# A change to a kernel

A Trainium2 kernel in raw Bass. Each change is traced through the code before it is run; then its result is given, and at the end why.

## The inputs

From the reference program:

~~~python
D_MODEL = 1024
BATCH = 1
SEQ = 1024
DEPTH = 2
DEC_BATCH = 1
DEC_SEQ = 256
PAST_LEN = 128
N_EVEN = (DEPTH + 1) // 2
N_ODD = DEPTH // 2
D_FF = 4 * D_MODEL
EPS = 1e-6
GDN_HEADS = 4
GDN_DK = 128
GDN_DV = 128
GDN_CONV = 5
GDN_CHUNK = 64
GDN_W = GDN_HEADS * GDN_DV
GDN_COLS = 4 * GDN_W + 4 * GDN_HEADS
RWKV_HEADS = 8
RWKV_N = 64
RWKV_W = RWKV_HEADS * RWKV_N
RWKV_DECAY_LORA = 64
RWKV_AAA_LORA = 64
RWKV_GATE_LORA = 128
RWKV_LN_EPS = 64e-5
RWKV_COLS = 3 * RWKV_W + 2 * RWKV_DECAY_LORA + 2 * RWKV_AAA_LORA + RWKV_GATE_LORA
P_EVEN = GDN_COLS + RWKV_COLS
MLA_HEADS = 8
MLA_Q_LORA = 256
MLA_KV_LORA = 128
MLA_NOPE = 128
MLA_ROPE = 64
MLA_V = 128
ROPE_BASE = 10000.0
Q_BLOCK = 128
P_ODD = MLA_Q_LORA + MLA_KV_LORA + MLA_ROPE
kernel_name = 'hybrid_gdn_rwkv7_mla_encoder'
~~~

The reference program's inputs, by name, type and shape:

~~~text
x_prompt: float32 [1, 1024, 1024]
x_sample: float32 [1, 256, 1024]
norm_mix_pre: float32 [2, 1024]
norm_mix_post: float32 [2, 1024]
norm_ffn_pre: float32 [2, 1024]
norm_ffn_post: float32 [2, 1024]
w_ff1: float32 [2, 1024, 4096]
w_ff2: float32 [2, 4096, 1024]
w_in_even: float32 [1, 1024, 3984]
w_out_even: float32 [1, 1024, 1024]
gdn_conv: float32 [1, 5, 1536]
gdn_A_log: float32 [1, 2, 4]
gdn_dt_bias: float32 [1, 2, 4]
gdn_o_norm: float32 [1, 128]
rwkv_mu: float32 [1, 2, 1920]
rwkv_w0: float32 [1, 2, 512]
rwkv_w2: float32 [1, 2, 64, 512]
rwkv_a0: float32 [1, 2, 512]
rwkv_a2: float32 [1, 2, 64, 512]
rwkv_g2: float32 [1, 128, 512]
rwkv_k_k: float32 [1, 512]
rwkv_k_a: float32 [1, 512]
rwkv_r_k: float32 [1, 8, 64]
rwkv_ln_g: float32 [1, 512]
rwkv_ln_b: float32 [1, 512]
w_in_odd: float32 [1, 1024, 448]
mla_q_norm: float32 [1, 256]
mla_w_q_b: float32 [1, 256, 1536]
mla_kv_norm: float32 [1, 128]
mla_w_kv_b: float32 [1, 128, 2048]
w_out_odd: float32 [1, 1024, 1024]
~~~

## The kernel

This version passes the check below. Parts that the changes do not touch are left out, as marked.

~~~python
import math
from contextlib import ExitStack
import numpy as np
import concourse.bass as bass
from concourse import mybir
F32 = mybir.dt.float32
F32R = mybir.dt.float32r
I32 = mybir.dt.int32
ACT = mybir.ActivationFunctionType
ALU = mybir.AluOpType
AX = mybir.AxisListType
P = 128
# ... lines 13 to 35 left out
LEVELS = 7
# ... lines 37 to 45 left out
        self.eng, self.sem, self.i, self.per, self.before, self.n = eng, sem, i, per, before, 0
# ... lines 47 to 73 left out
def residual_norm(nc, E, x_src, x_dst, hT, ident, gain_rows, X, g_post, g_pre, up=None, columns=None, rows_stored=None):
# ... lines 75 to 86 left out
    ps = [E.stack.enter_context(nc.psum_tensor(f"{E.tag}_ps{j}", [P, KB, P], F32)) for j in range(2)]
# ... lines 88 to 104 left out
    with nc.Block() as block:
# ... lines 106 to 176 left out
        def _(pool):
            if mixed:
                for t in range(TILES):
                    pool.wait_ge(loaded[t % AHEAD], 16 * (t // AHEAD) + 16)
                    pool.wait_ge(mix_scaled, t + 1)
                    pool.tensor_tensor(x_new(t), X[:, t, :], x_old[t % AHEAD][:, :], ALU.add).then_inc(x_updated, 1)
# ... lines 183 to 279 left out
def in_projections(nc, E, hT, columns, gates, conv_w, mu, o_norm_w, conv_dst, shift_dst, z_dst, ins, after):
    CONV, SHIFT = CONV_BLOCKS // 3, RWKV_BLOCKS // 3
    TURNS = CONV + SHIFT
    LAST = TURNS - 1
# ... lines 284 to 297 left out
    bank = E.banks(8)
# ... lines 299 to 304 left out
    z_loaded, o_norm_loaded, z_w_high, z_w_low, z_product, z_silu, z_done, ab_done = (
        E.sem(n) for n in ("z_loaded", "o_norm_loaded", "z_w_high", "z_w_low", "z_product", "z_silu", "z_done", "ab_done"))
    CREDIT = 3
    with nc.Block() as block:
# ... lines 309 to 381 left out
        def _(pe):
# ... lines 383 to 392 left out
            for t in range(TILES):
                if t == 0:
                    pe.wait_ge(copied, 9 * LAST + 2 + CREDIT)
# ... lines 396 to 400 left out
                for half in range(2):
# ... lines 402 to 405 left out
                    last.then_inc(z_product, 1)
# ... lines 407 to 421 left out
        def _(act):
# ... lines 423 to 450 left out
            turn(LAST, False, False)
            for t in range(TILES):
                act.wait_ge(z_product, 2 * t + 1)
# ... lines 454 to 456 left out
                act.wait_ge(z_product, 2 * t + 2)
                act.activation(z[t % 2][:, H:GW], bank[2 * (t % 4) + 1][:, 0:REST], ACT.Silu).then_inc(z_silu, 1)
        @block.vector
        def _(dve):
# ... lines 461 to 467 left out
            link(dve.tensor_tensor(shift_tap[:, :, 1], raw_tap[:, :, 0], raw_tap[:, :, 1], ALU.add))
            link(dve.tensor_scalar(shift_tap[:, :, 1], shift_tap[:, :, 1], -1.0, 1.0, ALU.mult, ALU.add))
            link(dve.tensor_copy(shift_tap[:, :, 0], raw_tap[:, :, 0]))
            link(dve.tensor_copy(shift_tap[:, :, 2], raw_tap[:, :, 1]))
            def mix(i, turn, tap, n_taps, link):
                reach = n_taps // 2
                for j in range(3):
# ... lines 475 to 478 left out
                    for u in range(n_taps):
# ... lines 480 to 483 left out
                        elif u < n_taps - 1:
                            link(dve.scalar_tensor_tensor(out, src, c, out, ALU.mult, ALU.add))
                        else:
                            dve.scalar_tensor_tensor(out, src, c, out, ALU.mult, ALU.add).then_inc(taps_done, 1)
# ... lines 488 to 508 left out
def feed_forward(nc, E, rows, ident, hT, acc, up, gain_rows, g_post, x_src, x_dst, stored_later=None):
    GB = 2
    GROUPS = D_FF // (GB * P)
    NQ = len(PIECES)
# ... lines 513 to 521 left out
    bank = [ups[j // 2][:, j % 2, :] for j in range(4)]
# ... lines 523 to 536 left out
    LAST = GROUPS - 1
    UP = GB * NQ
    DOWN = TILES * 2
    UNITS = [(q, b) for q in range(NQ) for b in range(GB)]
    BEFORE_FIRST = 4
    TURNS = ((4, 5), (6, 7), (8, 9))
# ... lines 543 to 552 left out
    with nc.Block() as block:
# ... lines 554 to 576 left out
        def _(pe):
# ... lines 578 to 590 left out
            def group(i, first, last_group=False):
                pe.wait_ge(w1_low, i + 1)
                for u, (q, b) in enumerate(UNITS):
# ... lines 594 to 623 left out
            group(LAST, False, True)
        @block.scalar
        def _(act):
# ... lines 627 to 629 left out
            def group(i, first, more):
                def high(u):
                    q, b = UNITS[u]
# ... lines 633 to 638 left out
                for u, (q, b) in enumerate(UNITS):
# ... lines 640 to 662 left out
            group(LAST, False, False)
            act.wait_ge(eps_set, 1)
            for t in range(TILES):
                act.wait_ge(added, DOWN * LAST + (2 * t + 2 + 4))
# ... lines 667 to 670 left out
        def _(pool):
# ... lines 672 to 680 left out
            for t in range(TILES):
                pool.wait_ge(x_loaded[t % RING], 16 * (t // RING) + 16)
                pool.wait_ge(mix_scaled, t + 1)
                pool.tensor_tensor(acc[:, t, :], acc[:, t, :], x_old[t % RING], ALU.add).then_inc(x_updated, 1)
        @block.vector
        def _(dve):
# ... lines 687 to 698 left out
            def group(i, first, last_group=False):
                def low(u):
                    q, b = UNITS[u]
# ... lines 702 to 705 left out
                for u, (q, b) in enumerate(UNITS):
# ... lines 707 to 717 left out
                for u in range(DOWN):
# ... lines 719 to 722 left out
                    else:
                        dve.tensor_tensor(a, a, out_of(u), ALU.add).then_inc(added, 1)
# ... lines 725 to 734 left out
            group(LAST, False, True)
            scale(TILES - 1)
            dve.wait_ge(mix_scaled, TILES)
def prepare_tokens(nc, E, ins, ident, eps, gates, rates, conv_fm, shift_fm, fm_both, fm_dir, tm_both, tm_dir, first):
# ... lines 739 to 758 left out
    bank = E.banks(8)
# ... lines 760 to 781 left out
    with nc.Block() as block:
# ... lines 783 to 989 left out
        def _(pool):
# ... lines 991 to 1003 left out
            for n in range(TILES):
# ... lines 1005 to 1017 left out
                link(pool.tensor_tensor(tb[j][:, 4, :], tb[j][:, 4, :], ln_b, ALU.add))
# ... lines 1019 to 1021 left out
        def _(dve):
            dve.memset(eps[:, :], EPS).then_inc(s["setup"], 1)
            dve.wait_ge(s["params"], PARAMS)
            dve.tensor_scalar(one_ka[:, :], k_a[:, :], -1.0, 1.0, ALU.mult, ALU.add).then_inc(s["setup"], 1)
            dve.wait_ge(s["rate_params"], 16 * 6)
            link = Chain(dve, s["rate_chain"])
            link(dve.tensor_tensor(rc[:, :, :], gates[:, :, 0:2 * GH], bcm(dt[:, :], TILES), ALU.add))
# ... lines 1029 to 1032 left out
            link(dve.tensor_tensor(ra[:, :, :], ra[:, :, :], rb[:, :, :], ALU.add))
# ... lines 1034 to 1042 left out
            for n in range(TILES):
# ... lines 1044 to 1049 left out
                for d in range(2):
# ... lines 1051 to 1053 left out
                    dve.tensor_tensor(k_dir, k_dir, k_rest[j][:, :, :], ALU.add).then_inc(s["k_dir"], 1)
                if n >= 2:
                    dve.wait_ge(td_stored[j], 32 * (n // 2))
                for d in range(2):
                    dve.wait_ge(s["w_product"], 2 * n + d + 1)
                    dve.tensor_tensor(td[d][j][:, :], bank[W_BANK[d]][:, :], w0[:, d * RW:(d + 1) * RW], ALU.add).then_inc(s["w_in"], 1)
# ... lines 1060 to 1062 left out
                link(dve.tensor_tensor(rksum[j][:, :, :], fd[0][j][:, 1, :, :], fd[1][j][:, 1, :, :], ALU.add))
# ... lines 1064 to 1084 left out
            link(dve.tensor_tensor(tb[j][:, 4, :], tb[j][:, 4, :], ln_b, ALU.add))
# ... lines 1086 to 1102 left out
def recurrences(nc, E, ins, ident, rates, shift_fm, fm_both, fm_dir, tm_both, tm_dir, out):
    G, GR = 6, 4
# ... lines 1105 to 1110 left out
    LAST = LEVELS - 1
# ... lines 1112 to 1118 left out
    Y = [E.sb(f"Y{j}", [P, GR, P]) for j in range(2)]
# ... lines 1120 to 1125 left out
    fd = [E.sb(f"fd{d}", [P, 2, RB, P]) for d in range(2)]
    tb = [E.sb(f"tb{d}", [P, 3, GW]) for d in range(2)]
    td = [E.sb(f"td{d}", [P, RW]) for d in range(2)]
    AR = [E.sb(f"AR{d}", [P, RB, 2, P]) for d in range(2)]
    BK = [E.sb(f"BK{d}", [P, 2, RW]) for d in range(2)]
    S_g = [E.sb(f"S_g{d}", [P, GH, P]) for d in range(2)]
    S_r = [E.sb(f"S_r{d}", [P, RB, 2, RN]) for d in range(2)]
    rest = [E.sb(f"rest{d}", [P, RB, 2]) for d in range(2)]
    head_cols = E.sb("head_cols", [P, 2])
    e_pos = [E.sb(f"e_pos{d}", [P, RB, EDGES]) for d in range(2)]
    e_neg = [E.sb(f"e_neg{d}", [P, RB, EDGES]) for d in range(2)]
    KD = [E.sb(f"KD{d}", [P, GH, P]) for d in range(2)]
    grow, decay = E.sb("grow", [P, GH, P]), [E.sb(f"decay{d}", [P, GH, P]) for d in range(2)]
    B = [e[:, :, :].rearrange("p h n -> p (h n)")[:, 0:GR * P].rearrange("p (h n) -> p h n", n=P) for e in e_pos]
    BT, KT = [f[:, 0, :, :] for f in fd], [f[:, 1, :, :] for f in fd]
    R = [gNM[:, :, :], gY[:, :, :]] + [NM[g // 2 - 1][:, :, (g % 2) * RN:(g % 2 + 1) * RN] for g in range(2, G)]
    U = [X[g][:, :, 0:width[g]] for g in range(G)]
    first_inverse = [gB[:, :, :], B[0], B[1]]
    inc_cols = [slice(1, EDGES), slice(0, P)]
    exc_cols = [slice(0, P), slice(1, EDGES)]
    start_col, end_col = [0, P], [P, 0]
    both_levels = E.sb("both_levels", [P, LEVELS, P])
    first_level = E.sb("first_level", [P, P])
    incl = [E.sb(f"incl{d}", [P, P]) for d in range(2)]
    excl = [E.sb(f"excl{d}", [P, P]) for d in range(2)]
    outside = [E.sb(f"outside{d}", [P, P]) for d in range(2)]
    sums = [E.sb(f"sums{d}", [P, EDGES]) for d in range(2)]
    keep = [E.sb(f"keep{d}", [P, TILES]) for d in range(2)]
    ones = E.sb("ones", [P, P])
    ps = E.stack.enter_context(nc.psum_tensor(f"{E.tag}_ps", [P, 8, 512], F32))
    RQ = Q - 1
    UNITS = LAST * RQ
    X_UNITS = UNITS - RQ
    SUM_CONSTS, SHIFT_CONSTS, CONSTS, CLEARED = 16 * 3, 16 * 4, 16 * 6, 12
    DVE_TILES = 7
    PER_DVE, DVE_BEFORE = 33, 11
    names = ("sum_consts", "shift_consts", "consts", "cleared", "g_rows", "g_sums", "g_shift", "g_decay", "gram", "gram_used", "w_sums", "w_exp",
# ... lines 1163 to 1169 stand in the diff
    s = {n: E.sem(n) for n in names}
    ar_in = [E.sem(f"ar_in{d}") for d in range(2)]
    dir_in = [E.sem(f"dir_in{d}") for d in range(2)]
    gdn_in = [E.sem(f"gdn_in{d}") for d in range(2)]
    v_in = [E.sem(f"v_in{d}") for d in range(2)]
    def nth(per, i, o, k):
        return per * i + (per * o + k)
    def head_of(half, slot):
        return 4 * half + 2 * (slot % 2) + slot // 2
    def tile(d, i, o=0):
        return i + o if d == 0 else i * -1 + (TILES - 1 - o)
    def heads(ap, n=P):
        return ap.rearrange("p (h n) -> p h n", n=n)
    def pairs_view(b):
        return ps[:, b:b + 2, :].rearrange("p b (h a n) -> p (b h) a n", h=2, a=2)
    def edges_view(b):
        return ps[:, b:b + 2, 0:2 * EDGES].rearrange("p b (h n) -> p b h n", n=EDGES)
    def by_bank(e):
        return e[:, :, :].rearrange("p (b h) n -> p b h n", h=2)
    def pair_slots(b, pair):
        return ps[:, b, 0:4 * RN].rearrange("p (a b n) -> p b a n", a=2, n=RN)[:, pair, :, :]
    def rate(name, d, t):
        return bc(rates[name][d][:, bass.ds(t, 1), :].rearrange("p o h -> p (o h)"), P)
    def unit(u):
        m, q = divmod(u, RQ)
        return m + 1, q + 1
    def in_halves(ap, m):
        return ap.rearrange("p h (a b n) -> p (h a) b n", b=2, n=1 << m)
    def mixed_halves(pair, m, first, h=None):
        n, rows = 1 << m, pair[:, :, :, :]
        at, blocks = (0, GR * P // (2 * n)) if h is None else (h * P, P // (2 * n))
        step = GR * P if first == 0 else -GR * P
        return bass.AP(rows.tensor, rows.offset + first * GR * P + at, [rows.ap[0], [2 * n, blocks], [step + n, 2], [1, n]])
    def x_halves(q, m, h=None):
        return mixed_halves(Xp[q], m, 1, h)
    def xt_halves(q, m):
        return mixed_halves(XTp[q], m, 0)
# ... lines 1207 to 1215 left out
    with nc.Block() as block:
# ... lines 1217 to 1271 left out
        def _(pe):
# ... lines 1273 to 1295 left out
            def gy(i, o, v):
                m = v + 1
                pe.wait_ge(s["g_masked"], nth(LAST, i, o, m))
# ... lines 1299 to 1301 left out
                else:
                    pe.wait_ge(s["gx_joined"], nth(LAST - 1, i, o, v))
                for h in range(GR):
                    last = pe.matmul(ps[:, 1, h * P:(h + 1) * P], gNM[:, h, :], x_halves(0, m, h), start=True, stop=True)
                last.then_inc(s["gy_product"], 1)
            def gz(i, o, v):
                m = v + 1
                pe.wait_ge(s["g_inner_out"], nth(LAST, i, o, m))
                pe.wait_ge(s["gy_out"], nth(LAST, i, o, m))
                if m < LAST:
# ... lines 1312 to 1316 left out
                last.then_inc(s["gzt_product"], 1)
            def turn(i, n, d, src):
                if n > 0:
                    pe.wait_ge(s["turned_out"], 4 * i + n)
                for k in range(RB):
                    last = pe.transpose(ps[:, 0, k * P:(k + 1) * P], src[d][:, k, :], ident[:, :])
                last.then_inc(s["turned"], 1)
            def pairs(b, src, made, d, half):
                for h in range(GR):
                    head = head_of(half, h)
                    base = RN * (head % 2)
                    last = pe.matmul(ps[:, b + h // 2, (h % 2) * 256:(h % 2) * 256 + 256],
                                     src[d][base:base + RN, head // 2, :], AR[d][base:base + RN, head // 2, :, :],
                                     start=True, stop=True)
                last.then_inc(s[made], 1)
            def b_pairs(i, n):
                d, half = B_ORDER[n]
                if n < 2:
                    pe.wait_ge(s["ar_ready"], 2 * i + n + 1)
                else:
                    pe.wait_ge(s["b_masked"], 4 * i + n - 1)
                    pe.wait_ge(s["b_pairs_used"], 4 * i + n - 1)
                pairs(4 + 2 * (n % 2), BT, "b_pairs", d, half)
            def first(i, q):
                pe.wait_ge(s["first_made"], 2 * i + q)
                for h in range(GR):
                    last = pe.transpose(ps[:, 3 - q, h * P:(h + 1) * P], first_inverse[q][:, h, :], ident[:, :])
                last.then_inc(s["first_turned"], 1)
            def y(i, u):
                m, q = unit(u)
                pe.wait_ge(s["masked"], UNITS * i + u + 1)
                if m == 1:
                    pe.wait_ge(s["x_first"], 2 * i + q)
                    pe.wait_ge(s["ones_set"], 4 * i + 4)
                else:
                    pe.wait_ge(s["x_joined"], X_UNITS * i + u - RQ + 1)
                for h in range(GR):
                    last = pe.matmul(ps[:, u % 2, h * P:(h + 1) * P], NM[u % 2][:, h, :], x_halves(q, m, h),
# ... lines 1355 to 1372 stand in the diff
                last.then_inc(s["zt_product"], 1)
            def g_right(i):
                pe.wait_ge(s["k_pairs_used"], 4 * i + 1)
                for d in range(2):
                    for h in range(GR):
                        last = pe.matmul(ps[:, 4 + d, h * P:(h + 1) * P], fb[d][:, 0, h, :], S_g[d][:, h, :],
                                         start=True, stop=True)
                    last.then_inc(s["g_right"], 1)
            def g_solve(i, d):
                pe.wait_ge(s["gxt_joined"], LAST * i + LAST)
                pe.wait_ge(s["g_right_out"], 2 * i + d + 1)
                for h in range(GR):
                    last = pe.matmul(ps[:, 4 + d, h * P:(h + 1) * P], XT[d][:, h, :], R[d][:, h, :], start=True, stop=True)
                last.then_inc(s["g_solved"], 1)
            def g_outs(i, d):
                pe.wait_ge(s["g_u"], 2 * i + d + 1)
                if d == 0:
                    pe.wait_ge(s["k_pairs_used"], 4 * i + 2)
                    pe.wait_ge(s["kdec"], 2 * i + 2)
                for h in range(GR):
                    pe.matmul(ps[:, 4 + d, h * P:(h + 1) * P], fb[d][:, 1, h, :], S_g[d][:, h, :], start=True, stop=True)
                for h in range(GR):
                    last = pe.matmul(ps[:, 6 + d, h * P:(h + 1) * P], A_o[d][:, h, :], U[d][:, h, :], start=True, stop=True)
                last.then_inc(s["g_outs"], 1)
            def g_state(i):
                for d in range(2):
                    pe.wait_ge(s["g_outs_used"], 2 * i + d + 1)
                    for h in range(GR):
                        last = pe.matmul(ps[:, 6 + d, h * P:(h + 1) * P], KD[d][:, h, :], U[d][:, h, :],
                                         start=True, stop=True)
                    last.then_inc(s["g_state"], 1)
            def right(i, g):
                d, half = direction[g], g % 2
                for pair in range(2):
                    pe.matmul(pair_slots(g + 2, pair), AR[d][:, 2 * half + pair, 0, :], S_r[d][:, 2 * half + pair, :, :],
                              start=True, stop=False)
                    for h in (pair, 2 + pair):
                        head = head_of(half, h)
# ... lines 1411 to 1427 left out
                        pe.matmul(o, A_o[g][:, h, :], U[g][:, h, :], start=False, stop=False)
                        pe.matmul(o, A_ov[g][:, h, :], tb[d][:, 2, head * RN:(head + 1) * RN], start=False,
                                  stop=(h == 2 + pair))
                for pair in range(2):
                    k = 2 * half + pair
                    o = ps[:, g + 2, 256 + pair * P:256 + (pair + 1) * P].rearrange("p (a n) -> p a n", a=2)
                    pe.matmul(o, BK[d][:, 0, k * P:(k + 1) * P], U[g].rearrange("p (a b) n -> p b a n", a=2)[:, pair, :, :],
                              start=True, stop=False)
                    last = pe.matmul(o, BK[d][:, 1, k * P:(k + 1) * P],
                                     tb[d][:, 2, k * P:(k + 1) * P].rearrange("p (a n) -> p a n", a=2),
                                     start=False, stop=True)
                last.then_inc(s["outs"], 1)
            def one_turn(i, more):
                gz(i, 0, 3)
                pe.wait_ge(s["k_rows"], 2 * i + 1)
                turn(i, 1, 0, KT)
                gy(i, 0, 4)
                b_pairs(i, 0)
                gz(i, 0, 4)
                pe.wait_ge(s["b_rows"], 2 * i + 2)
                turn(i, 2, 1, BT)
                b_pairs(i, 1)
                gy(i, 0, 5)
                b_pairs(i, 2)
                pe.wait_ge(s["k_rows"], 2 * i + 2)
                turn(i, 3, 1, KT)
                gz(i, 0, 5)
                b_pairs(i, 3)
                pe.wait_ge(s["b_masked"], 4 * i + 3)
                pe.wait_ge(s["b_pairs_used"], 4 * i + 3)
                pairs(4, KT, "k_pairs", *K_ORDER[0])
                pe.wait_ge(s["gx_joined"], (LAST - 1) * i + LAST - 1)
                first(i, 1)
                pe.wait_ge(s["b_masked"], 4 * i + 4)
                pe.wait_ge(s["b_pairs_used"], 4 * i + 4)
                pairs(6, KT, "k_pairs", *K_ORDER[1])
                first(i, 2)
# ... lines 1465 to 1477 stand in the diff
                        g_outs(i, u - 3)
                    elif u == 5:
                        g_state(i)
                        if more:
                            g_sums(i, 1, 0)
                    elif u == 6 and more:
                        g_sums(i, 1, 1)
                    elif u == 7 and more:
                        pe.wait_ge(s["g_state_used"], 2 * i + 2)
                        gram(i, 1, 0)
                    elif u == 8 and more:
                        pe.wait_ge(s["g_shift"], 2 * i + 4)
                        gram(i, 1, 1)
                    elif u == 9:
                        if more:
                            pe.wait_ge(s["gram_used"], 2 * i + 3)
                        else:
                            pe.wait_ge(s["g_state_used"], 2 * i + 2)
                        pairs(6, KT, "k_pairs", *K_ORDER[2])
                    elif u == 10:
# ... lines 1498 to 1503 stand in the diff
                pe.wait_ge(s["k_pairs_used"], 4 * i + 4)
                for d in range(2):
                    pe.wait_ge(v_in[d], 16 * i + 16)
                for g in range(2, G):
                    right(i, g)
                pe.wait_ge(s["xt_joined"], UNITS * i + UNITS)
                solve(i, 2)
                solve(i, 3)
                if more:
                    gy(i, 1, 0)
                solve(i, 4)
                solve(i, 5)
                if more:
                    gz(i, 1, 0)
                outs(i, 2)
                if more:
                    gy(i, 1, 1)
                outs(i, 3)
                if more:
                    gz(i, 1, 1)
                outs(i, 4)
                if more:
                    gy(i, 1, 2)
                    pe.wait_ge(s["outs_used"], 4 * i + 2)
                    w_sums(i, 1, 0)
                    gz(i, 1, 2)
                outs(i, 5)
                if more:
                    gy(i, 1, AHEAD)
                    pe.wait_ge(s["b_rows"], 2 * i + 3)
                    turn(i + 1, 0, 0, BT)
                    pe.wait_ge(s["outs_used"], 4 * i + 4)
                    w_sums(i, 1, 1)
            g_sums(0, 0, 0)
            gram(0, 0, 0)
            g_sums(0, 0, 1)
            pe.wait_ge(s["g_shift"], 2)
# ... lines 1541 to 1555 left out
        def _(act):
# ... lines 1557 to 1570 left out
                act.activation(fixed_columns(Xp[0], 0), ident_columns(), ACT.Copy).then_inc(s["g_ones_set"], 1)
                act.activation(fixed_columns(XTp[0], 1), ident_columns(), ACT.Copy).then_inc(s["g_ones_set"], 1)
            def g_xt_first(i, o):
                act.wait_ge(s["g_first_made"], nth(1, i, o, 1))
                act.activation(xt_halves(0, 0), in_halves(gB[:, :, :], 0), ACT.Copy).then_inc(s["g_xt_first"], 1)
            def g_x_first(i, o):
                act.wait_ge(s["g_first_turned"], nth(1, i, o, 1))
                act.activation(x_halves(0, 0), in_halves(heads(ps[:, 0, :]), 0), ACT.Copy).then_inc(s["g_x_first"], 1)
            def g_inner(i, o, v):
                m = v + 1
                if v == 0:
                    act.wait_ge(s["g_xt_first"], nth(1, i, o, 1))
                    act.wait_ge(s["g_x_first"], nth(1, i, o, 1))
                    act.wait_ge(s["g_ones_set"], nth(2, i, o, 2))
                else:
                    act.wait_ge(s["gxt_joined"], nth(LAST, i, o, v))
                act.activation(in_halves(gB[:, :, :], m), xt_halves(0, m), ACT.Copy).then_inc(s["g_inner_out"], 1)
            def g_y(i, o, v):
                act.wait_ge(s["gy_product"], nth(LAST, i, o, v + 1))
                act.activation(gY[:, :, :], heads(ps[:, 1, :]), ACT.Copy).then_inc(s["gy_out"], 1)
            def turned(i, n, d, part):
                act.wait_ge(s["turned"], 4 * i + n + 1)
                act.activation(BK[d][:, part, :], ps[:, 0, :], ACT.Copy).then_inc(s["turned_out"], 1)
            def xt_first(i, q):
                act.wait_ge(s["first_made"], 2 * i + q)
                act.activation(xt_halves(q, 0), in_halves(first_inverse[q], 0), ACT.Copy).then_inc(s["xt_first"], 1)
            def x_first(i, q):
                act.wait_ge(s["first_turned"], 2 * i + q)
                act.activation(x_halves(q, 0), in_halves(heads(ps[:, 3 - q, :]), 0), ACT.Copy).then_inc(s["x_first"], 1)
            def inner(i, u):
                m, q = unit(u)
                if m == 1:
                    act.wait_ge(s["xt_first"], 2 * i + q)
                    act.wait_ge(s["first_turned"], 2 * i + q)
                    act.wait_ge(s["ones_set"], 4 * i + 4)
                else:
                    act.wait_ge(s["xt_joined"], UNITS * i + u - RQ + 1)
                act.activation(in_halves(B[u % 2], m), xt_halves(q, m), ACT.Copy).then_inc(s["inner_out"], 1)
# ... lines 1609 to 1614 stand in the diff
            def u_copy(i, g):
                act.wait_ge(s["solved"], 4 * i + g - 1)
                act.activation(U[g], heads(ps[:, g + 2, 0:4 * RN], RN), ACT.Copy).then_inc(s["u"], 1)
            def one_turn(i, more):
                turned(i, 1, 0, 1)
                g_inner(i, 0, 4)
                g_y(i, 0, 4)
                turned(i, 2, 1, 0)
                g_inner(i, 0, 5)
                g_y(i, 0, 5)
                turned(i, 3, 1, 1)
                xt_first(i, 1)
                x_first(i, 1)
                inner(i, 0)
                x_first(i, 2)
# ... lines 1630 to 1638 stand in the diff
                        act.wait_ge(s["g_state"], 2 * i + 2)
                        g_ones()
                if more:
                    g_xt_first(i, 1)
                right_copy(i, 2)
                if more:
                    g_x_first(i, 1)
                for g in range(3, G):
                    right_copy(i, g)
                u_copy(i, 2)
                u_copy(i, 3)
                if more:
                    g_inner(i, 1, 0)
                    g_y(i, 1, 0)
                u_copy(i, 4)
                u_copy(i, 5)
                if more:
                    g_inner(i, 1, 1)
                    xt_ones()
                    g_y(i, 1, 1)
                    g_inner(i, 1, 2)
                    g_y(i, 1, 2)
                    w_exp(i, 1, 0)
                    act.wait_ge(s["outs"], 4 * i + 3)
                    x_ones(1)
                    g_inner(i, 1, AHEAD)
                    act.wait_ge(s["outs"], 4 * i + 4)
                    x_ones(2)
                    g_y(i, 1, AHEAD)
                    turned(i + 1, 0, 0, 0)
                    w_exp(i, 1, 1)
            g_ones()
            xt_ones()
            for q in range(1, Q):
                x_ones(q)
            for d in range(2):
                decay_exp(0, 0, d)
            for d in range(2):
# ... lines 1677 to 1686 left out
        def _(pool):
# ... lines 1688 to 1696 left out
            def g_first(i, o):
                pool.wait_ge(s["gram_used"], nth(2, i, o, 2))
                pool.tensor_tensor(NTc[0][:, :, :], NTc[0][:, :, :], gY[:, :, :], ALU.add).then_inc(s["g_merged"], 1)
# ... lines 1700 to 1703 left out
                pool.tensor_tensor(gB[:, :, :], gB[:, :, :], bcm(ident[:, :], GR), ALU.add).then_inc(s["g_first_made"], 1)
# ... lines 1705 to 1709 left out
            def g_mask(i, o, v):
                if v > 0:
                    pool.wait_ge(s["gy_product"], nth(LAST, i, o, v))
                pool.tensor_tensor(gNM[:, :, :], NTc[0][:, :, :], bcm(both_levels[:, v + 1, :], GR),
                                   ALU.mult).then_inc(s["g_masked"], 1)
            def mask(i, u):
                m, q = unit(u)
                if u >= 2:
                    pool.wait_ge(s["y_product"], UNITS * i + u - 1)
                pool.tensor_tensor(NM[u % 2][:, :, :], NTc[q][:, :, :], bcm(both_levels[:, m, :], GR),
                                   ALU.mult).then_inc(s["masked"], 1)
            def kdec(i, d):
                pool.wait_ge(gdn_in[d], 32 * i + 32)
                pool.sem_inc(s["pool_tick"], 1)
                pool.tensor_tensor(KD[d][:, :, :], heads(tb[d][:, 0, :]), rate("exp_rest", d, tile(d, i)),
                                   ALU.mult).then_inc(s["kdec"], 1)
            def one_turn(i, more):
# ... lines 1727 to 1742 left out
                for u in range(9, UNITS):
# ... lines 1744 to 1758 left out
            pool.tensor_tensor(first_level[:, :], both_levels[:, 0, :], ident[:, :], ALU.add).then_inc(s["level_made"], 1)
# ... lines 1760 to 1765 left out
            pool.wait_ge(s["zt_product"], UNITS * TILES)
        @block.vector
        def _(dve):
            dve.memset(out[:, 0:DVE_TILES, :], 0.0).then_inc(s["cleared"], 1)
            dve.wait_ge(s["shift_consts"], SHIFT_CONSTS)
            def shift(link, i, o, d):
                t = tile(d, i, o)
                dve.wait_ge(s["g_sums"], nth(2, i, o, d + 1))
                link(dve.tensor_tensor(decay[d][:, :, :], heads(ps[:, 4 + d, :]), rate("G", d, t), ALU.subtract))
                dve.tensor_tensor(decay[d][:, :, :], decay[d][:, :, :], bcm(outside[d][:, :], GH),
                                  ALU.add).then_inc(s["g_shift"], 1)
# ... lines 1777 to 1786 left out
            def gx(i, o, v):
                m = v + 1
                if m < LAST:
                    dve.wait_ge(s["gz_product"], nth(LAST - 1, i, o, m))
                    x = x_halves(0, m)
                    dve.tensor_tensor(x, x, in_halves(heads(ps[:, 2, :]), m), ALU.add).then_inc(s["gx_joined"], 1)
                dve.wait_ge(s["gzt_product"], nth(LAST, i, o, m))
                x = xt_halves(0, m)
                dve.tensor_tensor(x, x, in_halves(heads(ps[:, 3, :]), m), ALU.add).then_inc(s["gxt_joined"], 1)
            def b_rows(i, o, d):
                dve.wait_ge(s["w_exp"], nth(2, i, o, d + 1))
                dve.wait_ge(dir_in[d], nth(32, i, o, 32))
                dve.tensor_tensor(BT[d], BT[d], e_neg[d][:, :, inc_cols[d]], ALU.mult).then_inc(s["b_rows"], 1)
            def k_rows(d):
                dve.tensor_tensor(KT[d], KT[d], e_neg[d][:, :, inc_cols[d]], ALU.mult).then_inc(s["k_rows"], 1)
            def ar(link, i, d):
                dve.wait_ge(ar_in[d], 32 * i + 32)
                link(dve.scalar_tensor_tensor(AR[d][:, :, 0, :], fb[d][:, 2, :, :], -1.0, e_pos[d][:, :, exc_cols[d]],
                                              ALU.mult, ALU.mult))
                dve.tensor_tensor(AR[d][:, :, 1, :], rr[d][:, :, :], e_pos[d][:, :, inc_cols[d]],
                                  ALU.mult).then_inc(s["ar_ready"], 1)
            def b_masks(link, i, n):
                d, half = B_ORDER[n]
                g = 2 + 2 * d + half
                dve.wait_ge(s["b_pairs"], 4 * i + n + 1)
                v = pairs_view(4 + 2 * (n % 2))
                if d == 1:
                    dve.wait_ge(s["b_masked"], 4 * i + n)
                dve.copy_predicated(NTc[1 + half][:, :, :], bcm(excl[d][:, :].bitcast(I32), GR),
                                    v[:, :, 0, :]).then_inc(s["b_masked"], 1)
                dve.tensor_tensor(A_o[g][:, :, :], v[:, :, 1, :], bcm(incl[d][:, :], GR), ALU.mult).then_inc(s["b_pairs_used"], 1)
            def k_masks(link, i, n):
                d, half = K_ORDER[n]
                g = 2 + 2 * d + half
                dve.wait_ge(s["k_pairs"], 4 * i + n + 1)
                v = pairs_view((4, 6, 6, 4)[n])
                link(dve.tensor_tensor(A_v[g][:, :, :], v[:, :, 0, :], bcm(excl[d][:, :], GR), ALU.mult))
                dve.tensor_tensor(A_ov[g][:, :, :], v[:, :, 1, :], bcm(incl[d][:, :], GR), ALU.mult).then_inc(s["k_pairs_used"], 1)
# ... lines 1825 to 1836 stand in the diff
            def g_right(link, i, d):
                dve.wait_ge(s["g_right"], 2 * i + d + 1)
                link(dve.tensor_tensor(R[d], heads(ps[:, 4 + d, :]), rate("exp_G", d, tile(d, i)), ALU.mult))
                dve.tensor_tensor(R[d], heads(tb[d][:, 1, :]), R[d], ALU.subtract).then_inc(s["g_right_out"], 1)
            def g_u(i, d):
                dve.wait_ge(s["g_solved"], 2 * i + d + 1)
                dve.tensor_tensor(U[d], heads(ps[:, 4 + d, :]), rate("beta", d, tile(d, i)), ALU.mult).then_inc(s["g_u"], 1)
            def g_outs(link, i, d):
                t = tile(d, i)
                dve.wait_ge(s["g_outs"], 2 * i + d + 1)
                o = out[:, bass.ds(t, 1), 0:GW].rearrange("p o (h n) -> p (o h) n", n=P)
                link(dve.tensor_tensor(R[d], heads(ps[:, 4 + d, :]), rate("exp_G", d, t), ALU.mult))
                link(dve.tensor_tensor(o, o, R[d], ALU.add))
                dve.tensor_tensor(o, o, heads(ps[:, 6 + d, :]), ALU.add).then_inc(s["g_outs_used"], 1)
            def g_state(link, i, d):
                dve.wait_ge(s["g_state"], 2 * i + d + 1)
                link(dve.tensor_tensor(S_g[d][:, :, :], S_g[d][:, :, :], rate("exp_last", d, tile(d, i)), ALU.mult))
                dve.tensor_tensor(S_g[d][:, :, :], S_g[d][:, :, :], heads(ps[:, 6 + d, :]), ALU.add).then_inc(s["g_state_used"], 1)
            def outs(link, i, g):
                d, half = direction[g], g % 2
                dve.wait_ge(s["outs"], 4 * i + g - 1)
                o = out[:, bass.ds(tile(d, i), 1), GW + half * 4 * RN:GW + (half + 1) * 4 * RN].rearrange(
                    "p o (b a n) -> p (o a) b n", a=2, n=RN)
                state = S_r[d][:, 2 * half:2 * half + 2, :, :].rearrange("p k a n -> p (k a) n")
                link(dve.tensor_tensor(state, state, heads(ps[:, g + 2, 256:512], RN), ALU.add))
                dve.tensor_tensor(o, o, ps[:, g + 2, 0:4 * RN].rearrange("p (a b n) -> p a b n", a=2, n=RN),
                                  ALU.add).then_inc(s["outs_used"], 1)
                link(dve.tensor_tensor(state, state, bc(rest[d][:, 2 * half:2 * half + 2, :].rearrange("p k a -> p (k a)"), RN),
                                       ALU.mult))
            def one_turn(i, more):
                link = Chain(dve, s["dve_chain"], i, PER_DVE, DVE_BEFORE)
                ar(link, i, 1)
                gx(i, 0, 4)
                b_masks(link, i, 0)
                for d in range(2):
                    rests(i, d)
                k_rows(1)
                b_masks(link, i, 1)
                b_masks(link, i, 2)
                gx(i, 0, 5)
                b_masks(link, i, 3)
                k_masks(link, i, 0)
                for d in range(2):
                    flat = S_r[d][:, :, :, :].rearrange("p k a n -> p k (a n)")
                    scaled = dve.tensor_tensor(flat, flat, bc(e_neg[d][:, :, start_col[d]], P), ALU.mult)
                    if d == 0:
                        link(scaled)
# ... lines 1884 to 1890 stand in the diff
                    elif u < 3:
                        g_u(i, u - 1)
                    elif u < 5:
                        g_outs(link, i, u - 3)
                    elif u == 5:
                        g_state(link, i, 0)
                        if more:
                            shift(link, i, 1, 0)
                    elif u == 6:
                        g_state(link, i, 1)
                        if more:
                            shift(link, i, 1, 1)
                    elif u < 9:
                        if more:
# ... lines 1905 to 1910 stand in the diff
                outs(link, i, 3)
                if more:
                    gx(i, 1, 1)
                outs(link, i, 4)
                if more:
                    gx(i, 1, 2)
                    b_rows(i, 1, 0)
                    k_rows(0)
                    ar(link, i + 1, 0)
                outs(link, i, 5)
                dve.wait_ge(s["outs_used"], 4 * i + 4)
                if more:
                    gx(i, 1, AHEAD)
                    b_rows(i, 1, 1)
                    link.done()
            link = Chain(dve, s["dve_chain"])
            for d in range(2):
                shift(link, 0, 0, d)
            for d in range(2):
                gram(link, 0, 0, d)
            b_rows(0, 0, 0)
            k_rows(0)
            b_rows(0, 0, 1)
            for v in range(AHEAD):
                gx(0, 0, v)
            ar(link, 0, 0)
            gx(0, 0, AHEAD)
            assert link.n == DVE_BEFORE, link.n
            dve.wait_ge(s["consts"], CONSTS)
            dve.wait_ge(s["cleared"], CLEARED)
            for i in range(TILES):
                one_turn(i, i + 1 < TILES)
def gate_and_project(nc, E, ins, ident, mix, z_tm, tm_both, w_out, x_src, x_dst, g_post, g_pre, up):
    CHUNKS = 4
    PER = KB // CHUNKS
    FIRST = 3
    RING = 3
    gpost, gpre = E.sb("gpost", [P, D]), E.sb("gpre", [P, D])
# ... lines 1949 to 1963 left out
    ps = [E.stack.enter_context(nc.psum_tensor(f"{E.tag}_ps{j}", [P, 2, 512], F32)) for j in range(4)]
# ... lines 1965 to 1988 left out
    with nc.Block() as block:
# ... lines 1990 to 2101 left out
        def _(pool):
# ... lines 2103 to 2109 left out
            def add(t):
                pool.wait_ge(x_loaded[t % RING], 16 * (t // RING) + 16)
                pool.wait_ge(mix_scaled, t + 1)
                pool.tensor_tensor(x_row[t % RING], mix[:, t, :], x_row[t % RING], ALU.add).then_inc(x_updated, 1)
            scale(0)
            scale(1)
            for t in range(TILES + 1):
                if t >= 1:
                    add(t - 1)
# ... lines 2119 to 2121 left out
        def _(dve):
            link = Chain(dve, dve_chain)
            def centre(t):
                j, orr = t % 2, heads_r(t)
                link(dve.tensor_reduce(mean[j][:, :], orr, AX.X, ALU.add))
                link(dve.tensor_scalar(mean[j][:, :], mean[j][:, :], 1.0 / RN, None, ALU.mult))
                dve.tensor_tensor(orr, orr, bc(mean[j][:, :], RN), ALU.subtract).then_inc(centred, 1)
            def sums(t):
# ... lines 2130 to 2133 left out
                link(dve.tensor_reduce(stat[j][:, 0:GH], sq[j][:, 0:GW].rearrange("p (h n) -> p h n", n=GD), AX.X, ALU.add))
                dve.tensor_reduce(stat[j][:, GH:], sq[j][:, GW:].rearrange("p (h n) -> p h n", n=RN), AX.X,
                                  ALU.add).then_inc(summed, 1)
            def normalize(t):
# ... lines 2138 to 2144 left out
                dve.tensor_tensor(of_r, of_r, gb[j][:, 1, :], ALU.add).then_inc(used_r, 1)
# ... lines 2146 to 2191 left out
def latents(nc, E, ins, hT, spare, ql, kvl, kvlT, krA, krB, tables, row_scale, raw_weights):
# ... lines 2193 to 2209 left out
    bank = E.banks(8)
# ... lines 2211 to 2218 left out
    NQ = len(PIECES)
# ... lines 2220 to 2227 left out
    with nc.Block() as block:
# ... lines 2229 to 2323 left out
        def _(dve):
# ... lines 2325 to 2328 left out
            def rope(q):
# ... lines 2330 to 2336 left out
                dve.tensor_tensor(rot[:, 0:n], term[0][:, 0:n], term[1][:, 0:n], ALU.add).then_inc(turned, 1)
# ... lines 2338 to 2398 left out
def attend(nc, E, ins, ident, ql, kvl, kvlT, krA, krB, tables, row_scale, raw_weights, out):
    NQ = len(PIECES)
# ... lines 2401 to 2403 left out
    GROUPS = ALL // GROUP
# ... lines 2405 to 2416 left out
    ps = E.stack.enter_context(nc.psum_tensor(f"{E.tag}_ps", [P, 8, 512], F32))
# ... lines 2418 to 2450 left out
    with nc.Block() as block:
# ... lines 2452 to 2661 left out
        def _(pool):
            def turn_queries(g, q):
# ... lines 2664 to 2667 left out
                pool.tensor_tensor(rot[:, 0:n], term[0][:, 0:n], term[1][:, 0:n], ALU.add).then_inc(qr_turned, 1)
# ... lines 2669 to 2766 left out
def project_latent(nc, E, ins, ident, mix, w_out, x, g_post, g_pre, up):
# ... lines 2768 to 2778 left out
    ps = [E.stack.enter_context(nc.psum_tensor(f"{E.tag}_ps{j}", [P, 2, 512], F32)) for j in range(4)]
# ... lines 2780 to 2794 left out
    with nc.Block() as block:
# ... lines 2796 to 2879 left out
        def _(pool):
            for t in range(TILES):
                pool.wait_ge(loaded[t % RING], 16 * (t // RING) + 16)
                pool.wait_ge(mix_scaled, t + 1)
                pool.tensor_tensor(x_row[t % RING][:, :], mix[:, t, :], x_row[t % RING][:, :], ALU.add).then_inc(x_updated, 1)
# ... lines 2885 to 2938 left out
        ident = top.sb("ident", [P, P])
# ... lines 2940 to 3057 left out
~~~

## The check

Each version is built for the chip and then run in the instruction-level simulator with its race detector on. The run must end, and the outputs must be finite and agree with the reference within bounds. A version can fail by a data race, a semaphore race, a deadlock, NaN or inf, wrong values, a read of memory that it has not written, or a refusal by the build. The simulator fills memory that was never written with NaN and refuses most reads of bytes that still belong to an earlier tile. The race detector takes semaphore waits and drains, with what follows from them, as order. Queue order serves between TensorE's matmuls and transposes, except in the row-tile case below; on another engine it does not order a compute instruction's write after an earlier compute instruction's read, whatever the distance. It also counts as data races, when nothing orders them, two engines on one PSUM bank and 32-partition quadrant, reads included; two matmuls from different row tiles of one tiling mode into one bank and quadrant; and two Pool instructions in which different Q7 cores both read or both write the same 16 partitions, the cores being counted from each operand's start partition. A wait on an engine's compute instruction covers its earlier compute instructions. Most reads of SBUF or PSUM bytes last written under another tensor's name are refused, padding included.

## Change 1, to the kernel above

~~~diff
--- before.py
+++ after.py
@@ -1163,7 +1163,7 @@
              "b_rows", "k_rows", "ar_ready", "turned", "turned_out", "b_pairs", "b_pairs_used", "k_pairs", "k_pairs_used",
              "rest_made", "level_made", "b_masked", "first_made", "first_turned", "x_first", "xt_first", "ones_set",
              "g_merged", "g_first_masked", "g_first_made", "g_first_turned", "g_x_first", "g_xt_first", "g_ones_set",
-             "masked", "y_product", "inner_out", "y_out", "z_product", "zt_product", "x_joined", "xt_joined",
+             "masked", "y_product", "inner_out", "y_out", "z_product", "z_copied", "zt_product", "x_joined", "xt_joined",
              "g_masked", "gy_product", "g_inner_out", "gy_out", "gz_product", "gzt_product", "gx_joined", "gxt_joined",
              "kdec", "g_right", "g_right_out", "g_solved", "g_u", "g_outs", "g_outs_used", "g_state", "g_state_used",
              "state_scaled", "right", "right_out", "solved", "u", "outs", "outs_used", "dve_chain", "act_chain", "pool_tick")
@@ -1355,18 +1355,27 @@
                                      start=True, stop=True)
                 last.then_inc(s["y_product"], 1)
             def z(i, u):
-                m, q = unit(u)
                 pe.wait_ge(s["inner_out"], UNITS * i + u + 1)
                 pe.wait_ge(s["y_out"], UNITS * i + u + 1)
-                if m < LAST:
-                    if u > 0:
-                        pe.wait_ge(s["x_joined"], X_UNITS * i + u)
-                    for h in range(GR):
-                        last = pe.matmul(ps[:, 2, h * P:(h + 1) * P], B[u % 2][:, h, :], Y[u % 2][:, h, :],
-                                         start=True, stop=True)
-                    last.then_inc(s["z_product"], 1)
+                if u > 0:
+                    pe.wait_ge(s["z_copied"], X_UNITS * i + u)
+                for h in range(GR):
+                    last = pe.matmul(ps[:, 2, h * P:(h + 1) * P], B[u % 2][:, h, :], Y[u % 2][:, h, :],
+                                     start=True, stop=True)
+                last.then_inc(s["z_product"], 1)
+            def z_turn(i, u):
+                pe.wait_ge(s["z_copied"], X_UNITS * i + u + 1)
                 if u > 0:
                     pe.wait_ge(s["xt_joined"], UNITS * i + u)
+                else:
+                    pe.wait_ge(s["gxt_joined"], LAST * i + LAST)
+                for h in range(GR):
+                    last = pe.transpose(ps[:, 3, h * P:(h + 1) * P], Y[u % 2][:, h, :], ident[:, :])
+                last.then_inc(s["zt_product"], 1)
+            def zt_last(i, u):
+                pe.wait_ge(s["inner_out"], UNITS * i + u + 1)
+                pe.wait_ge(s["y_out"], UNITS * i + u + 1)
+                pe.wait_ge(s["xt_joined"], UNITS * i + u)
                 for h in range(GR):
                     last = pe.matmul(ps[:, 3, h * P:(h + 1) * P], Y[u % 2][:, h, :], B[u % 2][:, h, :],
                                      start=True, stop=True)
@@ -1465,13 +1474,16 @@
                 pe.wait_ge(s["turned_out"], 4 * i + 4)
                 y(i, 0)
                 g_right(i)
-                pe.wait_ge(s["gxt_joined"], LAST * i + LAST)
                 z(i, 0)
                 y(i, 1)
+                z_turn(i, 0)
                 for u in range(1, UNITS):
                     if u + 1 < UNITS:
                         y(i, u + 1)
-                    z(i, u)
+                    if u < X_UNITS:
+                        z(i, u)
+                    else:
+                        zt_last(i, u)
                     if u < 3:
                         g_solve(i, u - 1)
                     elif u < 5:
@@ -1498,6 +1510,8 @@
                         if more:
                             pe.wait_ge(s["gram_used"], 2 * i + 4)
                         pairs(4, KT, "k_pairs", *K_ORDER[3])
+                    if u < X_UNITS:
+                        z_turn(i, u)
                 if more:
                     g_first(i, 1)
                 pe.wait_ge(s["state_scaled"], i + 1)
@@ -1609,6 +1623,9 @@
             def y_copy(i, u):
                 act.wait_ge(s["y_product"], UNITS * i + u + 1)
                 act.activation(Y[u % 2][:, :, :], heads(ps[:, u % 2, :]), ACT.Copy).then_inc(s["y_out"], 1)
+            def z_copy(i, u):
+                act.wait_ge(s["z_product"], X_UNITS * i + u + 1)
+                act.activation(Y[u % 2][:, :, :], heads(ps[:, 2, :]), ACT.Copy).then_inc(s["z_copied"], 1)
             def right_copy(i, g):
                 act.wait_ge(s["right"], 4 * i + g - 1)
                 act.activation(R[g], heads(ps[:, g + 2, 0:4 * RN], RN), ACT.Copy).then_inc(s["right_out"], 1)
@@ -1630,9 +1647,13 @@
                 y_copy(i, 0)
                 xt_first(i, 2)
                 for u in range(UNITS):
-                    if u > 0:
-                        inner(i, u)
-                        y_copy(i, u)
+                    if u + 1 < UNITS:
+                        if u == 0:
+                            z_copy(i, u)
+                        y_copy(i, u + 1)
+                        if 0 < u < X_UNITS:
+                            z_copy(i, u)
+                        inner(i, u + 1)
                     if more and u in (6, 7):
                         decay_exp(i, 1, u - 6)
                     if more and u == 8:
@@ -1825,12 +1846,13 @@
             def rests(i, d):
                 dve.scalar_tensor_tensor(rest[d][:, :, :], bc(e_pos[d][:, :, end_col[d]], 2), keep[d][:, bass.ds(i, 1)],
                                          bcm(head_cols[:, :], RB), ALU.mult, ALU.mult).then_inc(s["rest_made"], 1)
-            def joins(i, u):
+            def x_join(i, u):
                 m, q = unit(u)
-                if m < LAST:
-                    dve.wait_ge(s["z_product"], X_UNITS * i + u + 1)
-                    x = x_halves(q, m)
-                    dve.tensor_tensor(x, x, in_halves(heads(ps[:, 2, :]), m), ALU.add).then_inc(s["x_joined"], 1)
+                dve.wait_ge(s["z_copied"], X_UNITS * i + u + 1)
+                x = x_halves(q, m)
+                dve.tensor_tensor(x, x, in_halves(Y[u % 2][:, :, :], m), ALU.add).then_inc(s["x_joined"], 1)
+            def xt_join(i, u):
+                m, q = unit(u)
                 dve.wait_ge(s["zt_product"], UNITS * i + u + 1)
                 x = xt_halves(q, m)
                 dve.tensor_tensor(x, x, in_halves(heads(ps[:, 3, :]), m), ALU.add).then_inc(s["xt_joined"], 1)
@@ -1884,7 +1906,10 @@
                 scaled.then_inc(s["state_scaled"], 1)
                 k_masks(link, i, 1)
                 for u in range(UNITS):
-                    joins(i, u)
+                    if u < X_UNITS:
+                        x_join(i, u)
+                    else:
+                        xt_join(i, u)
                     if u == 0:
                         for d in range(2):
                             g_right(link, i, d)
@@ -1905,6 +1930,8 @@
                             gram(link, i, 1, u - 7)
                     elif u < 11:
                         k_masks(link, i, u - 7)
+                    if u < X_UNITS:
+                        xt_join(i, u)
                 if more:
                     gx(i, 1, 0)
                 outs(link, i, 2)
~~~

### Trace

1. Hunks in order.
- Names: one semaphore more, `z_copied`.
- PE: `z` no longer computes the transposed product. `z_turn` transposes `Y[u % 2]` into bank 3, and `zt_last` is the old bank 3 matmul.
- PE schedule: the `gxt_joined` wait leaves the place before `z(i, 0)`. `z_turn(i, 0)` follows `y(i, 1)`. Units from `X_UNITS` up use `zt_last`, and `z_turn(i, u)` ends each earlier trip.
- ACT: `z_copy` puts bank 2 into `Y[u % 2]`. The loop runs `y_copy(u+1)`, `z_copy(u)`, `inner(u+1)`, with `z_copy(0)` ahead of `y_copy(1)`.
- DVE: `joins` becomes `x_join` (reads `Y`) and `xt_join` (reads bank 3), with the unit's job between them.

2. Constants. `LAST` is 6. `first_inverse` has three entries and `x_ones` is called for 1 and 2, so `Q` is taken as 3, giving `RQ` = 2, `UNITS` = 12, `X_UNITS` = 10. Units 0..9 have m = 1..5, and units 10 and 11 have m = 6. The old `m < LAST` equals u < 10.

3. Arithmetic. The matmul gives lhsT.T @ rhs, so bank 2 gets B.T Y. The old bank 3 product was Y.T B, its transpose per head. `pe.transpose(ps[:, 3, ...], Y[u % 2][:, h, :], ident[:, :])` gives the same once `Y` holds z. `x_join` adds the same `in_halves` view as before, only from SBUF. Units 10 and 11 keep Y as y, because `z_copy` is issued only for 0 and 0 < u < 10. Values agree.

4. Counts per turn. `z_product` comes from `z` ten times and `z_copied` from `z_copy` ten times. `zt_product` comes from ten `z_turn` and two `zt_last`, which is 12. `x_joined` is 10 and `xt_joined` is 12. Pool's closing wait `UNITS * TILES` on `zt_product` still holds. Each of these semaphores is raised only by compute instructions of one engine, so no wait can be met by a different increment.

5. Can `z_copy(u)` overwrite `Y[u % 2]` while `z(u)` reads it? It waits `z_product` at 10i+u+1, which the last matmul of `z(u)` raises. The earlier write by `y_copy(u)` is also behind it, since `z(u)` waited `y_out`. Closed.

6. Can `y_copy(u+2)` overwrite `Y[u % 2]` before its two new readers finish? `y_copy` waits only `y_product` of u+2.
- `x_join(u)`: `y(u+2)` waits `x_joined` at 10i + (u+2) - 2 + 1 = 10i+u+1, so `x_join(u)` is done. For u = 0, `y(2)` waits 1; for u = 9, `y(11)` waits 10.
- `z_turn(u)`: it ends trip u on PE, while `y(u+2)` opens trip u+1. For u = 0, `z_turn(0)` stands before the loop and `y(2)` is first inside it. MATMULs complete in program order, and a wait on one covers its predecessors.
Next turn, `y_copy(i+1, 0)` and `(i+1, 1)` follow `y` products issued after every transpose and after those `x_joined` waits. Both readers are ordered.

7. Bank 2. `z(u)` for u > 0 waits `z_copied` 10i+u, so ACT's previous read is over; DVE no longer reads bank 2 in this loop. For u = 0, the moved `gxt_joined` wait is missing here: is DVE still reading bank 2 for `gx`? The last bank 2 read in `gx` is m = 5, and `gx_joined` at 5i+5 is waited before `first(i, 1)`. That transpose fills bank 2 and `x_first(i, 1)` reads it. `z(0)` waits `inner_out` for `inner(i, 0)`, which ACT issues after `x_first(i, 1)`. After the loop, PE has waited `z_copied` 10i+10 in `z_turn(9)`, before `gz(i, 1, 0)`. No conflict.

8. Bank 3. `gx` with m = 6 reads it. `z_turn(0)` waits `gxt_joined` 6i+6 through its else branch, later turns wait `xt_joined` 12i+u, and `zt_last` does likewise. `y(1)` now runs ahead of that wait, but it writes bank 1, whose reader `x_first(2)` it awaits through `x_first` 2i+2. `g_solve` has its own `gxt_joined` wait. Banks 0 and 1 for `y(u+2)`: PE passed `z(u)`, which waited `y_out` u+1. Closed by those lines.

9. B reuse. `inner(u+1)` overwrites `B[(u+1) % 2]`, last read by `z(u-1)`. It waits `xt_joined` 12i+u, so `xt_join(u-1)`, hence `zt_product` of `z_turn(u-1)`, which PE issued after `z(u-1)`. `inner(1)` has m = 1 and waits `xt_first` and `first_turned` at 2i+2, covering both readers of `first_inverse[2]`.

10. DVE read-after-write on its own queue, where order alone does not serve. `x_join(u)` rereads what `x_join(u-2)` wrote: `z_copied`(u) comes from `z(u)`, from `y_out`(u), from `y(u)`, which waited `x_joined` u-1. `xt_join(u)` waits `zt_product` of `z_turn(u)`, which waited `xt_joined` u. Neither overlap is unordered.

11. Jobs moved ahead of `xt_join`: did any lean on `zt_product`? `g_right` writes `R[0]` = `gNM` and `R[1]` = `gY`; their PE readers precede the `g_right` product it waits for. `g_u`, `g_outs`, `g_state`, `shift` and `k_masks` each wait their own PE product. The bodies of `gram` and `g_sums` are left out. No link call was added or removed, so `PER_DVE` stands.

12. Deadlock, first trips. ACT: `z_copy(0)` needs `z(0)`, which needs `inner(0)` and `y_copy(0)`, both earlier on ACT. `y_copy(1)` needs `y(1)`, which follows `z(0)`. PE then waits `z_copied` 1 and `gxt_joined`, available. `y(2)` needs `x_join(0)`, first in DVE's loop. DVE's `g_right` needs PE's `g_right`, issued before `z(0)`; then `xt_join(0)` frees `inner(2)`. PE trip 1: `z(1)` needs `inner_out` 2; `g_solve(0)` needs `g_right_out`; DVE's `g_u(0)` needs that solve, which comes before `z_turn(1)`.

13. Middle trip, u = 7. ACT at 6 issues `inner(7)`, needing `xt_join(5)`, then `decay_exp(0)`. PE: `y(8)` needs `x_join(6)`, `z(7)`, `g_state_used` from DVE trip 6, gram. ACT: `y_copy(8)`, `z_copy(7)`, then `inner(8)` needs `xt_join(6)`. DVE: `x_join(7)`, `gram`, `xt_join(7)` after `z_turn(7)`. No engine awaits a later trip.

14. Last trips. Trip 9: `z_turn(9)` follows the pairs that `k_masks(2)` needs. Trip 10: `zt_last(10)` needs `inner(10)` (ACT trip 9, needing `xt_join(8)`), `y_out` 11 and `xt_joined` 10. Trip 11: `inner(11)` at ACT trip 10 needs `xt_join(9)`; `zt_last(11)` needs `xt_joined` 11. Solves wait 12. No cycle appears. Pool's lines 1727 to 1742 are left out, but no count it could await was changed.

15. Legality. ACT copies PSUM to SBUF. `x_join` takes two SBUF inputs starting at partition 0. The transposes have the form of `first` with fp32 PSUM output. `z_copy` writes all of `Y` before `z_turn` or `x_join` reads it. About eighty semaphores are printed.

16. Weighing. The riskiest new access is `z_turn` and `x_join` reading a `Y` that `y_copy(u+2)` reuses; the `x_joined` wait in `y` and PE's program order close it. The left-out bodies remain a small uncertainty. The forecast is a pass.

Verdict before the run: it passes the check (chance of passing: 88 in 100).

### Result

The version passed the check. It also gave the right result on a Trainium2 chip.

## Why change 1 passed

A near version failed with a data race:

~~~text
PsumBankConflict: PSUM bank conflict (core 0): Activation READ(scan_ps) and the earlier DVE READ(scan_ps) both use PSUM bank 2, partitions 0-31, and nothing orders them: the earlier instruction is DVE instruction #362 and engine Activation is only synchronized with DVE instructions through #357.
Prior Instruction I-12264 : DVE TensorTensor wait:S[scan_z_product]>=1 out=[dt.float32@scan_X1_set+512:[[1024, 128], [4, 128], [-510, 2], [1, 2]]] in=[dt.float32@scan_X1_set+512:[[1024, 128], [4, 128], [-510, 2], [1, 2]], dt.float32@scan_ps_set+1024:[[4096, 128], [1, 512]]] op=AluOpType.add  update:S[scan_x_joined]++1
[cut]
~~~

From that version to this one:

~~~diff
--- before.py
+++ after.py
@@ -1359,5 +1359,4 @@
                 pe.wait_ge(s["y_out"], UNITS * i + u + 1)
                 if u > 0:
-                    pe.wait_ge(s["x_joined"], X_UNITS * i + u)
                     pe.wait_ge(s["z_copied"], X_UNITS * i + u)
                 for h in range(GR):
@@ -1850,7 +1849,7 @@
             def x_join(i, u):
                 m, q = unit(u)
-                dve.wait_ge(s["z_product"], X_UNITS * i + u + 1)
+                dve.wait_ge(s["z_copied"], X_UNITS * i + u + 1)
                 x = x_halves(q, m)
-                dve.tensor_tensor(x, x, in_halves(heads(ps[:, 2, :]), m), ALU.add).then_inc(s["x_joined"], 1)
+                dve.tensor_tensor(x, x, in_halves(Y[u % 2][:, :, :], m), ALU.add).then_inc(s["x_joined"], 1)
             def xt_join(i, u):
                 m, q = unit(u)
~~~

The change breaks most easily at PSUM bank 2, partitions 0-31 and up, after `z(i, u)`. ACT must evacuate z into `Y[u % 2]` so that PE can transpose it, and DVE must still add z into X.

In the near version both engines read bank 2 on the same event. `z_copy` waits `z_product`, and `x_join` also waited `z_product` and read `heads(ps[:, 2, :])`. The message shows that pair: an Activation read against DVE `TensorTensor` with `wait:S[scan_z_product]>=1`, output in X and `scan_ps` at element 1024, the start of bank 2. The check counts two engines' reads of one bank and quadrant as a conflict when nothing orders them, and the PSUM page reports the collision for a ScalarE read with a VectorE read on trn2.

Here `x_join` reads `in_halves(Y[u % 2][:, :, :], m)` in SBUF and waits `dve.wait_ge(s["z_copied"], X_UNITS * i + u + 1)`. In the loop over units bank 2 then has a single reader, and `pe.wait_ge(s["z_copied"], X_UNITS * i + u)` in `z` is enough before the next write.

The new reads of `Y` are kept from `y_copy(u+2)` by `pe.wait_ge(s["x_joined"], X_UNITS * i + u - RQ + 1)` in `y`, and by `z_turn(u)` preceding `y(u+2)` on PE.

The trace in hindsight. The forecast was right. Step 7 decided it: "DVE no longer reads bank 2 in this loop", with `z_copied` holding the next `z`; the near run shows the conflict this removes. Step 6 closes the cost of moving that read to `Y`: for u = 9, `y(11)` waits `x_joined` 10, recounted as 11 - 2 + 1.

Step 15, "About eighty semaphores are printed", holds on a recount: 72 names with `z_copied`, and eight direction semaphores, make eighty.

Steps 11 and 14 left `gram`, `g_sums` and Pool's loop bodies unread; the run settles those doubts for the simulator, and the chip run gave the right result.

To carry over. When a PSUM result gains a second consumer on another engine, check whether both read the bank on the same semaphore, since two reads collide too; if one reads an SBUF copy instead, check what holds back that copy's next overwrite.
